# A change to a kernel

A Trainium2 kernel in Tile. Each change is traced through the code before it is run; then its result is given, and at the end why.

## The inputs

From the reference program:

~~~python
D_MODEL = 2048
BATCH = 1
SEQ = 256
DEPTH = 1
DEC_BATCH = 8
DEC_SEQ = 4
PAST_LEN = 256
PAGE_SIZE = 128
D_RNN = D_MODEL // 2
RNN_BLOCKS = 8
RNN_BLK = D_RNN // RNN_BLOCKS
RNN_CONV = 4
LRU_C = 8.0
HEAD_DIM = 128
D_ATT = D_MODEL // 2
N_HEADS = D_ATT // HEAD_DIM
N_KV = 2
HPG = N_HEADS // N_KV
KV_W = 2 * N_KV * HEAD_DIM
CMP_BLOCK = 32
CMP_STRIDE = 16
SLC_BLOCK = 64
TOPK = 8
WINDOW = 512
WIN_Q_BLOCK = 128
D_FF = 3 * D_MODEL
FFN_CONV = 3
D_IN = 2 * D_RNN + D_ATT + 3 * KV_W + 3 * N_HEADS + 2 * D_MODEL
RMS_EPS = 1e-6
NEG = -1e30
FORCE = 1e9
kernel_name = 'hawk_nsa_convffn_step'
~~~

The reference program's inputs, by name, type and shape:

~~~text
x_prompt: float32 [1, 256, 2048]
x_sample: float32 [8, 4, 2048]
cache_kv_cmp: float32 [1, 20, 128, 2, 2, 128]
cache_kv_slc: float32 [1, 20, 128, 2, 2, 128]
cache_kv_win: float32 [1, 8, 256, 2, 2, 128]
state_rnn_h: float32 [1, 8, 1024]
state_rnn_conv: float32 [1, 8, 3, 1024]
state_ffn_conv: float32 [1, 8, 2, 6144]
page_table: int32 [8, 2]
norm_mix: float32 [1, 2048]
w_in: float32 [1, 2048, 8728]
rnn_conv_w: float32 [1, 4, 1024]
rnn_conv_b: float32 [1, 1024]
rnn_wa: float32 [1, 8, 128, 128]
rnn_ba: float32 [1, 1024]
rnn_wx: float32 [1, 8, 128, 128]
rnn_bx: float32 [1, 1024]
rnn_lambda: float32 [1, 1024]
cmp_w: float32 [1, 2, 32, 128, 128]
cmp_pos: float32 [1, 2, 32, 128]
w_proj_rnn: float32 [1, 1024, 2048]
w_proj_att: float32 [1, 1024, 2048]
w_out: float32 [1, 2048, 2048]
norm_ffn: float32 [1, 2048]
ffn_w_gate: float32 [1, 2048, 6144]
ffn_w_up: float32 [1, 2048, 6144]
ffn_conv_w: float32 [1, 3, 6144]
ffn_conv_b: float32 [1, 6144]
ffn_w_down: float32 [1, 6144, 2048]
norm_final: float32 [2048]
~~~

## The kernel

This version passes the check below. Parts that the changes do not touch are left out, as marked.

~~~python
import math
from contextlib import ExitStack
import numpy as np
import concourse.bass as bass
import concourse.tile as tile
from concourse import mybir
from concourse._compat import with_exitstack
F32 = mybir.dt.float32
F32R = mybir.dt.float32r
BF16 = mybir.dt.bfloat16
I32 = mybir.dt.int32
AF = mybir.ActivationFunctionType
ALU = mybir.AluOpType
AX = mybir.AxisListType
PSUM = bass.MemoryType.PSUM
P = 128
D = 2048
NP = 256
NB = 8
TS = 4
NS = NB * TS
N = NP + NS
KD = D // P
DR = 1024
RB = DR // P
NH = 8
NG = 2
HPG = NH // NG
DFF = 6144
FB = DFF // P
NPOOL = 20
EPS = 1e-6
BIG = 1e30
SC = 1.0 / math.sqrt(P)
RW = 3 + NP + NB * (3 + TS)
RC = RW - 3
FW = 2 + NP + NB * (2 + TS)
FC = FW - 2
RS = 320
SLOPE = [2.0 ** -(h + 1) for h in range(NH)]
V_GM, V_GF, V_GL = 0, 16, 32
V_CW, V_CB, V_BA, V_BX, V_LAM = 48, 80, 88, 96, 104
V_FW, V_FB = 112, 256
V_N = 304
C_ID, C_NDP, C_NDC, C_CM, C_SL = 0, 128, 512, 544, 576
C_NDS, C_NDSC, C_SLR, C_REP, C_MP, C_RM = 584, 872, 1000, 1002, 1130, 1134
C_N = 1142
def constants():
# ... lines 49 to 51 left out
    for o, t0, n in ((0, 0, 128), (128, 128, 256)):
        d = (t[:, None] + t0) - np.arange(n)[None, :]
        c[:, C_NDP + o:C_NDP + o + n] = np.where(d >= 0, -d, -BIG)
    for tb in range(2):
        n = np.arange(16)
        d = (t[:, None] + tb * 128) - (16 * n + 31)[None, :]
        ok = (d >= 0) & (n < 15)[None, :]
        c[:, C_NDC + 16 * tb:C_NDC + 16 * tb + 16] = np.where(ok, -d, -BIG)
        c[:, C_CM + 16 * tb:C_CM + 16 * tb + 16] = ok
    c[:, C_SL:C_SL + 8] = np.array(SLOPE)[None, :]
    b, p, s = t // 16, (t // 4) % 4, t % 4
    c[:, C_NDS:C_NDS + 256] = -(256 + s[:, None] - np.arange(256)[None, :])
    kb, ks = np.arange(NS) // TS, np.arange(NS) % TS
    ok = (b[:, None] == kb[None, :]) & (ks[None, :] <= s[:, None])
    c[:, C_NDS + 256:C_NDS + 288] = np.where(ok, -(s[:, None] - ks[None, :]), -BIG)
    kb, kn = t // 16, t % 16
    ok = (b[:, None] == kb[None, :]) & (kn < 15)[None, :]
    c[:, C_NDSC:C_NDSC + 128] = np.where(ok, -(256 + s[:, None] - (16 * kn + 31)[None, :]), -BIG)
    for g in range(NG):
        c[:, C_SLR + g] = np.array(SLOPE)[g * HPG + p]
# ... lines 72 to 76 left out
def body(ctx, tc, a, o):
    nc = tc.nc
    V, S, G, T = nc.vector, nc.scalar, nc.gpsimd, nc.tensor
    ctx.enter_context(tc.manual_schedule())
    cst = ctx.enter_context(tc.tile_pool(name="cst", bufs=1))
    wt = ctx.enter_context(tc.tile_pool(name="wt", bufs=3))
    hp = ctx.enter_context(tc.tile_pool(name="hp", bufs=1))
    tmp = ctx.enter_context(tc.tile_pool(name="tmp", bufs=2))
    ps = ctx.enter_context(tc.tile_pool(name="ps", bufs=2, space=PSUM))
    def bank(tag, bufs):
        return lambda: ps.tile([P, 512], F32, tag=tag, name="ps_" + tag, bufs=bufs)
    psg, pss, pst, pso, psb = bank("g", 2), bank("s", 2), bank("t", 1), bank("o", 1), bank("b", 2)
    def pool(name, side="left", bufs=1):
        cm = tc.tile_pool(name=name, bufs=bufs, side=side, reuse_waits="tile")
        return cm, cm.__enter__()
    def close(cm):
        cm.__exit__(None, None, None)
    def w_tiles(src, shape=(8, P)):
        raw = wt.tile([P, *shape], F32, tag="raw", name="raw", bufs=4)
        if src is not None:
            nc.sync.dma_start(raw, src)
        return raw
    def w_parts(raw):
        shape = list(raw.shape)
        wh = wt.tile(shape, F32R, tag="wh", name="wh", bufs=3)
        wl = wt.tile(shape, F32R, tag="wl", name="wl", bufs=3)
        return wh, wl
# ... lines 104 to 107 left out
    GN = len(srcs) - 1
# ... lines 109 to 118 left out
    def load_w():
        i = at_[0]
        at_[0] += 1
        while len(ready) < min(i + 3, len(srcs)):
# ... lines 123 to 126 left out
            if n == GN:
                w = wt.tile([P, KD, 64], F32R, tag="wh", name="wg2", bufs=3)
                V.memset(w[:, :, 24:32].bitcast(F32), 0.0)
                ready.append((w[:, :, 0:24], w[:, :, 32:56], w))
            else:
                ready.append(w_parts(raws[n]))
            split(*ready[n][:2], raws[n])
        return ready[i]
    def split(hi, lo, src, eng=V):
        S.activation(hi, src, AF.Copy)
        eng.tensor_sub(lo, src, hi.bitcast(F32))
    def split3(part, src):
        rest = ap.tile([P, 512], F32, tag="rest", name="rest", bufs=2)
        shape = part(0).shape
        r = rest[:, :int(np.prod(shape[1:]))]
        if len(shape) == 3:
            r = r.rearrange("p (a b) -> p a b", b=shape[2])
        elif len(shape) == 4:
            r = r.rearrange("p (a b c) -> p a b c", b=shape[2], c=shape[3])
        S.activation(part(0), src, AF.Copy)
        yield r
        S.activation(part(1), r, AF.Copy)
        V.tensor_sub(part(2), r, part(1))
    def mm3(out, wh, wl, xh, xl, first, last):
        T.matmul(out, wh, xh, start=first, stop=False)
        T.matmul(out, wh, xl, start=False, stop=False)
        T.matmul(out, wl, xh, start=False, stop=last)
    def unit(out, n, xh, xl):
        for i in range(n):
            wh, wl = load_w()
            for k in range(8):
                kk = 8 * i + k
                mm3(out, wh[:, k], wl[:, k], xh[:, kk], xl[:, kk], kk == 0, kk == 8 * n - 1)
            if i < n - 1:
                yield
    late = []
    def run(gens, side=None):
        n = 0
        for g in gens:
            old, late[:] = late[:], []
            for _ in g:
                for f in old:
                    f()
                old, late[:] = late[:], []
                for f in (side or {}).get(n, ()):
                    f()
                n += 1
            late[:] = old + late
    vec = cst.tile([P, V_N], F32, name="vec")
    cs = cst.tile([P, C_N], F32, name="cs")
    ones = cst.tile([P, P], F32, name="ones")
    V.memset(ones, 1.0)
    mhalf = cst.tile([P, 4], F32, name="mhalf")
    V.memset(mhalf, -0.5)
    warm = tmp.tile([P, 4], F32, tag="rt", name="warm", bufs=1)
    ident = cs[:, C_ID:C_ID + P]
    def vcol(c, j):
        return vec[:, c + j:c + j + 1]
    def rows(pool, k, name, off, tag=None):
        t = pool.tile([P, k, RS], F32R, tag=tag or name, name=name)
        return t[:, :, off:off + N]
    hh = rows(hp, KD, "hh", 0)
    gap = hp.tile([P, 48], F32, tag="gap", name="gap")
    hl = rows(hp, KD, "hl", 8)
    def norm_in(x, gcol, hi, lo):
        S.activation(hi, x, AF.Copy, scale=gcol)
        V.scalar_tensor_tensor(lo, x, gcol, hi.bitcast(F32), op0=ALU.mult, op1=ALU.subtract)
    def squares(acc, x, first):
        if first:
            G.tensor_mul(acc[:, :N], x, x)
        else:
            sq = tmp.tile([P, N], F32, tag="sx", name="sq", bufs=2)
            G.tensor_mul(sq, x, x)
            G.tensor_add(acc[:, :N], acc[:, :N], sq)
    def new_acc():
        acc = tmp.tile([P, 384], F32, tag="cv", name="acc")
        V.memset(acc[:, N:], 0.0)
        return acc
    def rms_sum(q, acc, first, last):
        for tb in range(3):
            T.matmul(q[:, tb:tb + 1], acc[:, tb * P:(tb + 1) * P], ones[:, 0:1], start=first and tb == 0, stop=last,
                     skip_group_check=True)
    def rms_root(q):
        ms = tmp.tile([P, 4], F32, tag="ms", name="ms", bufs=1)
        V.tensor_scalar(ms[:, :3], q[:, :3], 1.0 / D, EPS, op0=ALU.mult, op1=ALU.add)
        rt = tmp.tile([P, 4], F32, tag="rt", name="rt", bufs=1)
        G.tensor_tensor(rt[:, :3], ms[:, :3], mhalf[:, :3], op=ALU.pow)
        return rt
    def rms_bcast(rt):
        q = pss()
        for tb in range(3):
            n = min(P, N - tb * P)
            T.matmul(q[:, tb * P:tb * P + n], rt[:, tb:tb + 1].to_broadcast([P, P]), ident[:, :n], start=True, stop=True)
        return q
    def rms_rows(q):
        rb = tmp.tile([P, N], F32, tag="rb", name="rb", bufs=1)
        S.activation(rb, q[:, :N], AF.Copy)
        return rb
    def wake(q, n):
        for _ in range(n):
            T.matmul(q[:, :P], ones, ones, start=True, stop=True)
    zcm, zp = pool("zp")
    q_sb = zp.tile([P, NH, N], F32, name="q_sb")
    xcm, xp = pool("xp", side="right")
    acc = new_acc()
    acc2 = q_sb[:, 0:2]
# ... lines 233 to 235 left out
    def x_load(c):
        xc = xp.tile([P, 2, N], F32, tag="xc", name="xc", bufs=3)
        raw = w_tiles(None)
        for k0, k1 in ((0, 1), (1, 2)) if c < 2 else ((0, 2),):
            nc.sync.dma_start(xc[:, k0:k1], a["x"][:, 2 * c + k0:2 * c + k1])
            (nc.sync if c + k0 else nc.scalar).dma_start(raw[:, 4 * k0:4 * k1], a["wkc"][c][:, 4 * k0:4 * k1])
        if c == 5:
            nc.sync.dma_start(vec[:, KD:], a["vec"][:, KD:])
            nc.sync.dma_start(cs, a["cst"])
        return xc, raw
    def x_squares(c, xc):
        i = 0 if c == 0 else 2 + 2 * (c % 2)
        sq = q_sb[:, i:i + 2]
        S.activation(sq, xc, AF.Square)
        return sq
    prev = None
    for c in range(8):
        xc, raw = x_load(c)
        if c == 0:
            S.activation(warm, mhalf, AF.Copy)
        wh, wl = w_parts(raw)
        for k2 in range(2):
            k = 2 * c + k2
            if c == 0:
                w4 = slice(4 * k2, 4 * k2 + 4)
                V.tensor_copy(wh[:, w4], raw[:, w4])
                norm_in(xc[:, k2], vcol(V_GM, k), hh[:, k], hl[:, k])
                V.tensor_sub(wl[:, w4], raw[:, w4], wh[:, w4].bitcast(F32))
                continue
            norm_in(xc[:, k2], vcol(V_GM, k), hh[:, k], hl[:, k])
            if c == 1:
                w4 = slice(4 * k2, 4 * k2 + 4)
                split(wh[:, w4], wl[:, w4], raw[:, w4])
            elif k2 == 0:
                split(wh, wl, raw)
        if prev is not None and c > 1:
            V.tensor_add(acc2, acc2, prev)
        prev = x_squares(c, xc)
        for k2 in range(2):
            k = 2 * c + k2
            if c == 0:
                for n, (w, x) in enumerate(((wh, hh), (wh, hl), (wl, hh))):
                    for j in range(4):
                        T.matmul(kz[j][:, :N], w[:, 4 * k2 + j], x[:, k], start=k == 0 and n == 0, stop=False)
            else:
                for j in range(4):
                    mm3(kz[j][:, :N], wh[:, 4 * k2 + j], wl[:, 4 * k2 + j], hh[:, k], hl[:, k], False, k == KD - 1)
    close(xcm)
    ycm, yp = pool("yp")
    kcm, kp = pool("kp", side="right")
    kv = [(yp if i else kp).tile([P, 4, N], F32, name=f"kv{i}") for i in range(3)]
    gt = yp.tile([56, N], F32, name="gt")
    kc = [yp.tile([P, NG, 9, 16], F32, name=f"kc{c}") for c in range(2)]
    yh = yp.tile([P, RB, N], F32R, name="yh")
    yl = yp.tile([P, RB, N], F32R, name="yl")
    rcm, rp = pool("rp", side="right")
    xr = rp.tile([P, RB, RW], F32, name="xr")
    gr = rp.tile([P, RB, N], F32, name="gr")
    st = rp.tile([P, RB, NB, 3], F32, name="st")
    h0 = rp.tile([P, RB, NB], F32, name="h0")
    A = rp.tile([P, RB, RW], F32, name="A")
    B = rp.tile([P, RB, RW], F32, name="B")
    C = rp.tile([P, RB, RW], F32, name="C")
    orn = rp.tile([P, RB, 36], F32, name="orn")
    nc.sync.dma_start(st, a["rcs"])
    nc.sync.dma_start(h0, a["rh0"])
    rb = None
    def samp(t):
        return t[:, :, 3 + NP:].rearrange("p k (b t) -> p k b t", t=3 + TS)
    def ptok(t):
        return t.rearrange("p (b t) -> p b t", t=TS)
# ... lines 307 to 310 left out
    def xr_out(j, q):
        V.tensor_mul(xr[:, j, 3:3 + NP], q[:, :NP], rb[:, :NP])
        V.tensor_mul(xs[:, j, :, 3:], ptok(q[:, NP:N]), ptok(rb[:, NP:]))
    qx = [psg(), psg()]
    lam = vec[:, V_LAM:V_LAM + 8]
    lt = [rp.tile([P, 8], F32, name=f"lt{i}") for i in range(6)]
    sp4 = rp.tile([P, 8], F32, name="sp4")
    mone = rp.tile([P, 1], F32, name="mone")
    V.memset(mone, -1.0)
    def r_lam0():
        V.tensor_scalar(lt[0], lam, -1.0, None, op0=ALU.mult)
        V.tensor_tensor(lt[1], lam, lt[0], op=ALU.min)
        S.activation(lt[2], lt[1], AF.Exp)
    def r_lam1():
        V.tensor_scalar(lt[3], lt[2], 2.0, None, op0=ALU.add)
        V.reciprocal(lt[3], lt[3])
        V.tensor_mul(lt[3], lt[3], lt[2])
        V.tensor_mul(lt[4], lt[3], lt[3])
        V.tensor_scalar(lt[5], lt[4], 1.0 / 19.0, None, op0=ALU.mult)
        for n in (17, 15, 13, 11, 9, 7, 5, 3):
            V.scalar_tensor_tensor(lt[5], lt[5], 1.0 / n, lt[4], op0=ALU.add, op1=ALU.mult)
        V.scalar_tensor_tensor(lt[5], lt[5], 1.0, lt[3], op0=ALU.add, op1=ALU.mult)
        V.tensor_scalar(lt[0], lt[0], 0.0, 4.0, op0=ALU.max, op1=ALU.mult)
        V.scalar_tensor_tensor(sp4, lt[5], 8.0, lt[0], op0=ALU.mult, op1=ALU.add)
# ... lines 335 to 355 left out
    pt_i = cst.tile([1, 2 * NB], I32, name="pt_i")
    nc.sync.dma_start(pt_i, a["pt"])
    pages = []
    def page(i):
        return bass.ds(pages[i], 1)
    def unit_xr(j):
        q = psg()
        yield from unit(q[:, :N], 2, hh, hl)
        xr_out(j, q)
        yield
    def unit_gr(j):
        q = psg()
        yield from unit(q[:, :N], 2, hh, hl)
        V.tensor_mul(gr[:, j], q[:, :N], rb)
        yield
    def unit_q(j):
        q = psg()
        yield from unit(q[:, :N], 2, hh, hl)
        V.scalar_tensor_tensor(q_sb[:, j], q[:, :N], SC / SLOPE[j], rb, op0=ALU.mult, op1=ALU.mult)
        yield
    def unit_kv(br, j):
        q = psg()
        yield from unit(q[:, :N], 2, hh, hl)
        V.tensor_mul(kv[br][:, j], q[:, :N], rb)
        if j == 3:
            nc.gpsimd.dma_start(o[f"kv{br}"], kv[br])
        yield
    cvs = {}
    def r_conv0(j):
        cv = tmp.tile([P, RC], F32, tag="cv", name="cv")
        S.activation(cv, xr[:, j, 3:3 + RC], AF.Identity, scale=vcol(V_CW + 24, j), bias=vcol(V_CB, j))
        wab = rp.tile([P, 2, P], F32, tag="wab", name="wab", bufs=2)
        nc.gpsimd.dma_start(wab, a["wab"][j])
        cvs[j] = cv, wab
    def r_conv1(j):
        cv = cvs[j][0]
        for w in range(3):
            V.scalar_tensor_tensor(cv, xr[:, j, w:w + RC], vcol(V_CW + 8 * w, j), cv, op0=ALU.mult, op1=ALU.add)
    def r_parts(j):
        cv, wab = cvs[j]
        cvp = [rp.tile([P, RC], F32R, tag=f"cv{i}", name=f"cv{i}", bufs=2) for i in range(2)]
        wp = [rp.tile([P, 2, P], F32R, tag=f"wab{i}", name=f"wab{i}", bufs=2) for i in range(2)]
        split(*cvp, cv, G)
        split(*wp, wab, G)
        cvs[j] = cv, wp, cvp
    def r_gate0(j):
        cv, wp, cvp = cvs[j]
        q = pss(), pss()
        for i in range(2):
            mm3(q[i][:, :RC], wp[0][:, i], wp[1][:, i], *cvp, True, True)
        cvs[j] = cv, *q
    def r_gate1(j):
        cv, pr, pi = cvs[j]
        S.activation(A[:, j, :RC], pr[:, :RC], AF.Sigmoid, bias=vcol(V_BA, j))
        S.activation(C[:, j, :RC], pi[:, :RC], AF.Sigmoid, bias=vcol(V_BX, j))
        S.activation(A[:, j, :RC], A[:, j, :RC], AF.Tanh, scale=sp4[:, j:j + 1])
        G.tensor_mul(C[:, j, :RC], C[:, j, :RC], cv)
        G.tensor_scalar(B[:, j, :RC], A[:, j, :RC], 1.0, None, op0=ALU.add)
    def r_gate2(j):
        V.reciprocal(B[:, j, :RC], B[:, j, :RC])
    def r_gate3(j):
        S.activation(B[:, j, :RC], B[:, j, :RC], AF.Identity, scale=2.0, bias=mone)
    def r_sqrt(j):
        S.activation(A[:, j:j + 2, :RC], A[:, j:j + 2, :RC], AF.Sqrt)
    def r_gelu(j):
        S.activation(gr[:, j:j + 2], gr[:, j:j + 2], AF.Gelu_apprx_tanh)
    def r_scan0(j):
        V.scalar_tensor_tensor(A[:, j, :RC], B[:, j, :RC], 1.0, A[:, j, :RC], op0=ALU.add, op1=ALU.mult)
        V.tensor_mul(A[:, j, :RC], A[:, j, :RC], C[:, j, :RC])
    def r_scan1(j):
        V.tensor_tensor_scan(C[:, j, :NP], B[:, j, :NP], A[:, j, :NP], 0.0, op0=ALU.mult, op1=ALU.add)
    def r_samples():
        for t in range(TS):
            pv = h0 if t == 0 else samp(C)[:, :, :, t - 1]
            V.tensor_mul(samp(C)[:, :, :, t], samp(B)[:, :, :, t], pv)
            V.tensor_add(samp(C)[:, :, :, t], samp(C)[:, :, :, t], samp(A)[:, :, :, t])
        G.tensor_copy(orn[:, :, 0:1], C[:, :, NP - 1:NP])
        G.tensor_copy(orn[:, :, 1:9], samp(C)[:, :, :, TS - 1])
        G.tensor_copy(orn[:, :, 9:12], xr[:, :, NP:NP + 3])
        for j in range(RB):
            G.tensor_copy(orn[:, j, 12:36].rearrange("p (b t) -> p b t", t=3), xs[:, j, :, TS:TS + 3])
        nc.gpsimd.dma_start(o["rnn"], orn)
    def r_out0(j):
        y = gr[:, j]
        V.tensor_mul(y[:, :NP], C[:, j, :NP], y[:, :NP])
        V.tensor_mul(ptok(y[:, NP:]), samp(C)[:, j, :, 0:TS], ptok(y[:, NP:]))
    def r_out1(j):
        split(yh[:, j], yl[:, j], gr[:, j])
    side = {}
    def at(n, f, *args):
        side.setdefault(n, []).append(lambda: f(*args))
    for j in range(RB):
        for i, f in ((0, r_conv0), (1, r_conv1), (2, r_parts), (3, r_gate0), (4, r_gate1), (6, r_gate2), (7, r_gate3)):
# ... lines 449 to 457 left out
    at(37, r_samples)
    run([unit_xr(j) for j in range(2, RB)] + [unit_gr(j) for j in range(RB)] + [unit_q(j) for j in range(NH)], side)
    close(rcm)
    ccm, cp = pool("cp", side="right")
    zero = cp.tile([P, 2], F32R, name="zero")
    V.memset(zero.bitcast(F32), 0.0)
    pos = cp.tile([P, 2, 32], F32, name="pos")
    nc.gpsimd.dma_start(pos, a["pos"])
    def cmp_load(c, b):
        if not pages:
            pages.extend(nc.sync.value_load(pt_i[0:1, i:i + 1], min_val=0, max_val=NPOOL - 1) for i in range(2 * NB))
        sg = cp.tile([P, 2, 16, 16], F32, tag="sg", name="sg", bufs=8)
        for pg in range(2):
            nc.sync.dma_start(sg[:, pg], a["cmp"][page(2 * b + pg), c].rearrange("o p l n -> (o p) l n"))
        sgs[c, b] = sg
    sgs, chs = {}, {}
    def cmp_rows(t, b):
        return t[:, :, 2:290].rearrange("p l (a x s) -> p a l x s", a=2, s=9)[:, :, :, :, b]
    def cmp_prompt(t, g):
        return t[:, :, 2:290].rearrange("p l (n g s) -> p l n g s", g=2, s=9)[:, :, :, g, 8]
    def cmp_tiles(c, lh):
        ch = cp.tile([P, 8, 292], F32R, tag="ch", name="ch", bufs=2)
        cl = cp.tile([P, 8, 292], F32R, tag="cl", name="cl", bufs=2)
        l0 = 8 * lh
        for g in range(NG):
            split(cmp_prompt(ch, g), cmp_prompt(cl, g),
                  kv[0][:, c * 2 + g, :NP].rearrange("p (n l) -> p l n", l=16)[:, l0:l0 + 8, :])
        for k in range(2):
            for g in range(2):
                split(ch[:, :, 290 * k + g], cl[:, :, 290 * k + g], pos[:, c, 16 * k + l0:16 * k + l0 + 8])
        chs[c, lh] = ch, cl
    def cmp_split(c, lh, b):
        (ch, cl), sg = chs[c, lh], sgs[c, b]
        split(cmp_rows(ch, b), cmp_rows(cl, b), sg[:, :, 8 * lh:8 * lh + 8, :])
# ... lines 492 to 506 left out
                yield
    def cmp_out(c, pc):
        pb = tmp.tile([P, 2], F32, tag="pb", name="pb")
        V.tensor_copy(pb, pc[:, 0:2])
        V.tensor_add(pb, pc[:, 272:274], pb)
        for g in range(NG):
            V.tensor_scalar(kc[c][:, g, :, 0:15], pc[:, 2:272].rearrange("p (n g s) -> p s n g", s=9, g=2)[:, :, :, g],
                            pb[:, 0:1], None, op0=ALU.add)
    def unit_gn():
        w = load_w()[2]
        q = psg()
        for k in range(KD):
            T.matmul(q[:56, :N], w[:, k, 0:56], hh[:, k], start=k == 0, stop=False)
            T.matmul(q[:56, :N], w[:, k, 0:56], hl[:, k], start=False, stop=k == KD - 1)
        V.tensor_mul(gt, q[:56, :N], rb[:56])
        yield
    V.memset(kc[0], 0.0)
    V.memset(kc[1], 0.0)
    side = {}
    at(0, cmp_tiles, 0, 0)
    at(1, cmp_tiles, 0, 1)
    for b in range(NB):
        at(b, cmp_load, 0, b)
        at(3 + b, cmp_split, 0, 0, b)
        at(3 + b, cmp_split, 0, 1, b)
        at(8 + b, cmp_load, 1, b)
    at(13, cmp_tiles, 1, 0)
    at(17, cmp_tiles, 1, 1)
    for b in range(NB):
        at(14 + b // 2, cmp_split, 1, 0, b)
        at(18 + b // 2, cmp_split, 1, 1, b)
    run([unit_kv(1, j) for j in range(4)] + [unit_kv(2, 0), unit_kv(2, 1), unit_cmp(0), unit_kv(2, 2), unit_kv(2, 3),
                                             unit_gn(), unit_cmp(1)], side)
    close(ccm)
    close(kcm)
    mcm, mp = pool("mp", side="right")
    mA = mp.tile([P, KD, N], F32, name="mA")
    acm, ap = pool("ap")
    def unit_gate(w, j):
        q = psg()
        yield from unit(q[:, :N], 2, hh, hl)
        th = tmp.tile([P, N], F32, tag="th", name="th")
        V.tensor_mul(th, q[:, :N], rb)
        S.activation(th, th, AF.Tanh, scale=0.5)
        return th
    def part_a(j):
        th = yield from unit_gate(a["wga"], j)
        yield
        q = psg()
        yield from unit(q[:, :N], 1, yh, yl)
        V.scalar_tensor_tensor(mA[:, j], th, 1.0, q[:, :N], op0=ALU.add, op1=ALU.mult)
        yield
    gts = ap.tile([P, 3, 24], F32, name="gts")
    gs = ap.tile([P, 6], F32, name="gs")
    def p_gates():
        gq = pst()
        V.memset(gts, 0.0)
        for tb in range(3):
            n = min(P, N - tb * P)
            T.transpose(gq[:n, tb * 64:tb * 64 + 56], gt[:, tb * P:tb * P + n], ident[:56, :56])
        for tb in range(3):
            n = min(P, N - tb * P)
            S.activation(gts[:n, tb], gq[:n, tb * 64:tb * 64 + 24], AF.Copy)
            V.tensor_add(gts[:n, tb], gq[:n, tb * 64 + 32:tb * 64 + 56], gts[:n, tb])
        S.activation(gts, gts, AF.Tanh, scale=0.5)
        V.tensor_scalar(gts, gts, 0.5, 0.5, op0=ALU.mult, op1=ALU.add)
    def p_rows():
        gq = pst()
        T.matmul(gq[:, :24], cs[:NS, C_REP:C_REP + P], gts[:NS, 2], start=True, stop=True)
        so = tmp.tile([P, NB, 16], F32, tag="sx", name="so", bufs=2)
        gsr = so.rearrange("p a b -> p (a b)")[:, :24].rearrange("p (x h) -> p x h", h=HPG)
        V.tensor_mul(gsr, gq[:, :24].rearrange("p (x h) -> p x h", h=HPG),
                     cs[:, C_MP:C_MP + HPG].unsqueeze(1).to_broadcast([P, 6, HPG]))
        V.tensor_reduce(gs, gsr, axis=AX.X, op=ALU.add)
    qs = ap.tile([P, NG, NB, 16], F32, name="qs")
    qr = ap.tile([P, NG, NB, 3, 16], BF16, name="qr")
    def p_queries():
        for g in range(NG):
            V.tensor_copy(qs[:, g].rearrange("p b (h t) -> p b h t", t=TS),
                          q_sb[:, g * HPG:(g + 1) * HPG, NP:].rearrange("p h (b t) -> p b h t", t=TS))
    def p_queries3():
        for g in range(NG):
            for r in split3(lambda x: qr[:, g, :, x], qs[:, g]):
                V.tensor_sub(r, qs[:, g], qr[:, g, :, 0])
    vn = ap.tile([P, 2, NG, 2, P], F32, name="vn")
    vs = ap.tile([NS, 2, NG, P], F32, name="vs")
    def p_values(br, g):
        q = psb()
        for tb in range(2):
            T.transpose(q[:, tb * P:(tb + 1) * P], kv[br][:, 2 + g, tb * P:(tb + 1) * P], ident)
        T.transpose(q[:NS, 256:384], kv[br][:, 2 + g, NP:], ident)
        S.activation(vn[:, br - 1, g], q[:, :256].rearrange("p (b e) -> p b e", b=2), AF.Copy)
        S.activation(vs[:, br - 1, g], q[:NS, 256:384], AF.Copy)
    vcs = ap.tile([P, NG, P], F32, name="vcs")
    vcp = ap.tile([P, NH, P], F32, name="vcp")
    def p_cmp_copy():
        vr = pct[:, :P].rearrange("p (h n) -> p h n", n=16)
        for h in range(NH):
            G.tensor_copy(vr[:, h], kc[1][:, h // HPG, 8])
    def p_cmp_values():
        vr = pct[:, :P].rearrange("p (h n) -> p h n", n=16)
        q = pss()
        for g in range(NG):
            T.transpose(q[:, P + g * P:2 * P + g * P], kc[1][:, g, 0:8].rearrange("p b n -> p (b n)"), ident)
        T.transpose(q[:, 0:P], vr.rearrange("p h n -> p (h n)"), ident)
        rest = ap.tile([P, 512], F32, tag="rest", name="vc", bufs=2)
        S.activation(rest[:, :P], q[:, :P], AF.Copy)
        G.tensor_mul(vcp, rest[:, :P].unsqueeze(1).to_broadcast([P, NH, P]),
                     cs[:, C_RM:C_RM + NH].unsqueeze(2).to_broadcast([P, NH, P]))
        S.activation(vcs, q[:, P:3 * P].rearrange("p (g e) -> p g e", g=2), AF.Copy)
    pcs = ap.tile([P, 2, NH, 16], F32, name="pcs")
    t16 = ap.tile([P, 2, NH], F32, name="t16")
    pct = ap.tile([P, NP], F32, name="pct")
    def p_cmp_score(h0):
        if h0 == 0:
            sx["pc"] = pss()
        for h in range(h0, h0 + 2):
            for tb in range(2):
                T.matmul(sx["pc"][:, tb * 128 + h * 16:tb * 128 + h * 16 + 16], q_sb[:, h, tb * P:(tb + 1) * P],
                         kc[0][:, h // HPG, 8], start=True, stop=True)
    def p_cmp_soft():
        q = sx["pc"]
        for tb in range(2):
            V.tensor_add(pcs[:, tb], q[:, tb * 128:tb * 128 + 128].rearrange("p (h n) -> p h n", n=16),
                         cs[:, C_NDC + 16 * tb:C_NDC + 16 * tb + 16].unsqueeze(1).to_broadcast([P, NH, 16]))
        V.tensor_reduce(t16, pcs, axis=AX.X, op=ALU.max)
        for tb in range(2):
            G.tensor_sub(pcs[:, tb], pcs[:, tb], t16[:, tb].unsqueeze(2).to_broadcast([P, NH, 16]))
            G.tensor_mul(pcs[:, tb], pcs[:, tb], cs[:, C_SL:C_SL + 8].unsqueeze(2).to_broadcast([P, NH, 16]))
    def p_cmp_exp():
        S.activation(pcs, pcs, AF.Exp)
    def p_cmp_mask():
        def rows(tb):
            return cs[:, C_CM + 16 * tb:C_CM + 16 * tb + 16].unsqueeze(1).to_broadcast([P, NH, 16])
        for tb in range(2):
            G.tensor_mul(pcs[:, tb], pcs[:, tb], rows(tb))
    def p_cmp_norm():
        V.tensor_reduce(t16, pcs, axis=AX.X, op=ALU.add)
        V.tensor_scalar(t16, t16, 1e-30, None, op0=ALU.max)
        V.reciprocal(t16, t16)
        V.tensor_mul(t16, t16, gts[:, 0:2, 0:8])
        for tb in range(2):
            G.tensor_mul(pcs[:, tb], pcs[:, tb], t16[:, tb].unsqueeze(2).to_broadcast([P, NH, 16]))
    def p_cmp_turn():
        q = pss()
        for tb in range(2):
            T.transpose(q[:, tb * P:(tb + 1) * P], pcs[:, tb].rearrange("p h n -> p (h n)"), ident)
        S.activation(pct, q[:, :NP], AF.Copy)
    def soft0(key, sp, segs, nd, scale, gates):
        pr = ap.tile([P, 384], F32, tag="pr", name="pr", bufs=5)
        both = ap.tile([P, 4], F32, tag="mx", name="mx", bufs=5)
        mx, sm = both[:, 0:2], both[:, 2:4]
        for i, (s0, s1) in enumerate(segs):
            V.tensor_tensor_reduce(pr[:, s0:s1], sp[:, s0:s1], nd[:, s0:s1], 1.0, -3e38, op0=ALU.add, op1=ALU.max,
                                   accum_out=mx[:, i:i + 1])
        V.tensor_scalar(mx[:, :len(segs)], mx[:, :len(segs)], scale, -1.0, op0=ALU.mult, op1=ALU.mult)
        sx[key] = pr, mx, sm, segs, scale, gates
    def soft1(key):
        pr, mx, sm, segs, scale, gates = sx[key]
        for i, (s0, s1) in enumerate(segs):
            S.activation(pr[:, s0:s1], pr[:, s0:s1], AF.Exp, scale=scale, bias=mx[:, i:i + 1], accum_out=sm[:, i:i + 1])
    def soft2(key):
        pr, mx, sm, segs, scale, gates = sx[key]
        n = len(segs)
        V.tensor_scalar(sm[:, :n], sm[:, :n], 1e-30, None, op0=ALU.max)
        V.reciprocal(sm[:, :n], sm[:, :n])
        V.tensor_mul(sm[:, :n], sm[:, :n], gates)
    def soft3(key):
        pr, mx, sm, segs, scale, gates = sx[key]
        for i, (s0, s1) in enumerate(segs):
            S.activation(pr[:, s0:s1], pr[:, s0:s1], AF.Copy, scale=sm[:, i:i + 1])
    sx, pts, heads, pTs = {}, {}, {}, {}
    def h_score(h, br):
        g = h // HPG
        sp = pss()
        kT = kv[br][:, g]
        T.matmul(sp[:, 0:128], q_sb[:, h, 0:P], kT[:, 0:P], start=True, stop=True)
        T.matmul(sp[:, 128:384], q_sb[:, h, P:NP], kT[:, 0:NP], start=True, stop=True)
        soft0((h, br), sp, ((0, 128), (128, 384)), cs[:, C_NDP:C_NDP + 384], SLOPE[h], gts[:, 0:2, br * 8 + h])
    def h_turn(h, br):
        q = pst()
        for i in range(3):
            T.transpose(q[:, i * P:(i + 1) * P], sx[h, br][0][:, i * P:(i + 1) * P], ident)
        pTs[h, br] = ap.tile([P, 384], F32, tag="pT", name="pT", bufs=2)
        S.activation(pTs[h, br], q[:, :384], AF.Copy)
    def h_value(h, br):
        g = h // HPG
        if br == 1:
            heads[h] = pso()
        ot, pT = heads[h], pTs[h, br]
        T.matmul(ot[:, :NP], vn[:, br - 1, g, 0], pT[:, 0:NP], start=br == 1, stop=False)
        T.matmul(ot[:, P:NP], vn[:, br - 1, g, 1], pT[:, NP:384], start=False, stop=False)
        if br == 2:
            T.matmul(ot[:, :NP], vcp[:, h], pct, start=False, stop=True)
            S.activation(q_sb[:, h, :NP], ot[:, :NP], AF.Copy)
    def kslc(t, b):
        for pg in range(2):
            nc.sync.dma_start(t[:, pg], a["slk"][page(2 * b + pg)].rearrange("o p g t -> (o p) g t"))
    def vslc(t, b):
        for pg in range(2):
            nc.sync.dma_start(t[:, pg], a["slv"][page(2 * b + pg)].rearrange("o p g t -> (o p) g t"))
    def kwin(t, b):
        nc.sync.dma_start(t, a["wik"][b])
    def vwin(t, b):
        nc.sync.dma_start(t, a["wiv"][b])
    def s_load(kind, load, b):
        sx["raw", kind, b] = ap.tile([P, 2, NG, P], F32, tag="kt", name="kt", bufs=2)
        load(sx["raw", kind, b], b)
    def s_parts0(kind, b):
        raw = sx["raw", kind, b]
        k3 = ap.tile([P, 3, 2, NG, P], BF16, tag="k3", name="k3", bufs=3)
        g = split3(lambda x: k3[:, x], raw)
        G.tensor_sub(next(g), raw, k3[:, 0])
        sx[kind, b] = k3, g
    def s_parts1(kind, b):
        k3, g = sx[kind, b]
        for _ in g:
            pass
    def s_key(br, b):
        if b == 3:
            sx["ss"] = ap.tile([P, NG, 2, NB, 16], F32, tag="ss", name="ss")
        if b % 4 == 0:
            sx["s"] = [psb(), psb()]
        k3 = sx[f"k{br}", b][0]
        for g in range(NG):
            sT = sx["s"][g][:, :384].rearrange("p (a b x r) -> p a b x r", a=2, b=4, x=3)
            for pg in range(2):
                for x in range(3):
                    T.matmul(sT[:, pg, b % 4], k3[:, x, pg, g], qr[:, g, b], start=x == 0, stop=x == 2)
        if b % 4 == 3:
            for g in range(NG):
                sT = sx["s"][g][:, :384].rearrange("p (a b x r) -> p a b x r", a=2, b=4, x=3)
                V.tensor_reduce(sx["ss"][:, g, :, b - 3:b + 1], sT.rearrange("p a b x r -> p a b r x"), axis=AX.X,
                                op=ALU.add)
    def s_soft(br, g):
        ss = sx["ss"][:, g].rearrange("p a b r -> p (a b r)")
        sp = pss()
        for pg in range(2):
            T.transpose(sp[:, pg * P:(pg + 1) * P], ss[:, pg * P:(pg + 1) * P], ident)
        T.matmul(sp[:, 256:288], qs[:, g].rearrange("p b r -> p (b r)"), kv[br][:, g, NP:], start=True, stop=True)
        soft0(("p", br, g), sp, ((0, 288),), cs[:, C_NDS:C_NDS + 288], cs[:, C_SLR + g:C_SLR + g + 1],
              gs[:, br * 2 + g:br * 2 + g + 1])
    def s_turn(br, g):
        pr = sx["p", br, g][0]
        q = pss()
        for pg in range(2):
            T.transpose(q[:, pg * P:(pg + 1) * P], pr[:, pg * P:(pg + 1) * P], ident)
        T.transpose(q[:NS, 256:384], pr[:, 256:288], ident)
        pT = ap.tile([P, 2, NB, 3, 16], BF16, tag=f"pTs{br}{g}", name="pTs")
        pN = ap.tile([NS, NB, 16], F32, tag=f"pNs{br}{g}", name="pNs")
        src = q[:, :256].rearrange("p (a b r) -> p a b r", a=2, r=16)
        gen = split3(lambda x: pT[:, :, :, x], src)
        r = next(gen)
        V.tensor_copy(pN, q[:NS, 256:384].rearrange("p (b r) -> p b r", r=16))
        V.tensor_sub(r, src, pT[:, :, :, 0])
        pts[br, g] = (pT, pN, gen)
    def s_turn1(br, g):
        for _ in pts[br, g][2]:
            pass
    def s_cmp_soft(g):
        sp = pss()
        T.matmul(sp[:, :P], qs[:, g].rearrange("p b r -> p (b r)"), kc[0][:, g, 0:8].rearrange("p b n -> p (b n)"),
                 start=True, stop=True)
        soft0(("c", g), sp, ((0, 128),), cs[:, C_NDSC:C_NDSC + P], cs[:, C_SLR + g:C_SLR + g + 1], gs[:, g:g + 1])
    pcT = ap.tile([P, NG, NB, 16], F32, name="pcT")
    def s_cmp_turn():
        qt = pss()
        for g in range(NG):
            T.transpose(qt[:, g * P:(g + 1) * P], sx["c", g][0][:, :P], ident)
        V.tensor_copy(pcT, qt[:, :256].rearrange("p (g b r) -> p g b r", g=2, r=16))
    def s_first():
        sx["o"] = [psb()[:, :384].rearrange("p (b x r) -> p b x r", b=NB, x=3) for _ in range(NG)]
        for g in range(NG):
            ot = sx["o"][g]
            T.matmul(ot[:, :, 0], vcs[:, g], pcT[:, g], start=True, stop=False, skip_group_check=True)
            T.matmul(ot[:, :, 0], vs[:, 0, g], pts[1, g][1], start=False, stop=False, skip_group_check=True)
    def s_first2():
        for g in range(NG):
            T.matmul(sx["o"][g][:, :, 0], vs[:, 1, g], pts[2, g][1], start=False, stop=False, skip_group_check=True)
    def s_value(br, b):
        v3 = sx[f"v{br}", b][0]
        for g in range(NG):
            for pg in range(2):
                for x in range(3):
                    T.matmul(sx["o"][g][:, b], v3[:, x, pg, g], pts[br, g][0][:, pg, b], start=False,
                             stop=br == 2 and pg == 1 and x == 2, skip_group_check=True)
    def s_last():
        for g in range(NG):
            dst = q_sb[:, g * HPG:(g + 1) * HPG, NP:].rearrange("p h (b t) -> p b h t", t=TS)
            so = tmp.tile([P, NB, 16], F32, tag="sx", name="so", bufs=2)
            S.activation(so, sx["o"][g][:, :, 2], AF.Copy)
            V.tensor_add(so, sx["o"][g][:, :, 1], so)
            V.tensor_add(dst, sx["o"][g][:, :, 0].rearrange("p b (h t) -> p b h t", t=TS),
                         so.rearrange("p b (h t) -> p b h t", t=TS))
    side = {}
    at(0, p_queries)
    at(0, p_values, 1, 0)
    at(1, p_values, 1, 1)
    at(0, p_gates)
    at(1, p_queries3)
    at(2, p_values, 2, 0)
    at(3, p_values, 2, 1)
    for i in range(4):
        at(i, p_cmp_score, 2 * i)
    at(3, p_cmp_soft)
    at(3, p_cmp_copy)
    at(4, p_rows)
    at(5, p_cmp_exp)
    at(6, p_cmp_mask)
    at(6, p_cmp_values)
    at(8, p_cmp_norm)
    at(10, p_cmp_turn)
    for br, kind, load, n in ((1, "k1", kslc, 1), (2, "k2", kwin, 11), (1, "v1", vslc, 26), (2, "v2", vwin, 34)):
        for b in range(NB):
            m = n + b + (b // 4 if kind[0] == "k" else 0)
            at(m + 5, s_key if kind[0] == "k" else s_value, br, b)
    for i in range(2 * NH):
        n, h, br = 4 + int(i * 2.5), i // 2, 1 + i % 2
        at(n, h_score, h, br)
        at(n + 1, soft1, (h, br))
        at(n + 2, soft2, (h, br))
        at(n + 3, soft3, (h, br))
        at(n + 5, h_turn, h, br)
        at(n + 6, h_value, h, br)
    for g in range(NG):
        for n, key, first, last in ((15 + 2 * g, ("p", 1, g), (s_soft, 1, g), (s_turn, 1, g)),
                                    (25 + 2 * g, ("p", 2, g), (s_soft, 2, g), (s_turn, 2, g)),
                                    (7 + g, ("c", g), (s_cmp_soft, g), None)):
            at(n, *first)
            at(n + 1, soft1, key)
            at(n + 2, soft2, key)
            at(n + 3, soft3, key)
            if last:
                at(n + 5, *last)
                at(n + 6, s_turn1, *last[1:])
    at(12, s_cmp_turn)
    side.setdefault(30, []).insert(0, s_first)
    side.setdefault(38, []).insert(0, s_first2)
    for br, kind, load, n in ((1, "k1", kslc, 1), (2, "k2", kwin, 11), (1, "v1", vslc, 26), (2, "v2", vwin, 34)):
        for b in range(NB):
            m = n + b + (b // 4 if kind[0] == "k" else 0)
            at(m + 3, s_parts1, kind, b)
            at(m + 2, s_parts0, kind, b)
            at(m + 1, s_load, kind, load, b)
    at(46, s_last)
    run([part_a(j) for j in range(KD)], side)
    close(acm)
    close(ycm)
    fcm, fp = pool("fp", side="right")
    x2 = fp.tile([P, KD, N], F32, name="x2")
    fco = fp.tile([P, FB, 18], F32, name="fco")
    for c in range(4):
        nc.gpsimd.dma_start(x2[:, 4 * c:4 * c + 4], a["x"][:, 4 * c:4 * c + 4])
    fst = fp.tile([P, FB, 2 * NB], F32, name="fst")
    nc.gpsimd.dma_start(fst, a["fst"])
    ucm, up = pool("up")
    mh = rows(up, KD, "mh", 32)
    ml = rows(up, KD, "ml", 24)
    oh = rows(up, NH, "oh", 32)
    ol = rows(up, NH, "ol", 24)
    def o_parts():
        for h in range(NH):
            split(oh[:, h], ol[:, h], q_sb[:, h])
    def part_b(j):
        th = yield from unit_gate(a["wgb"], j)
        yield
        q = psg()
        yield from unit(q[:, :N], 1, oh, ol)
        m = tmp.tile([P, N], F32, tag="sx", name="m", bufs=2)
        V.scalar_tensor_tensor(m, th, 1.0, q[:, :N], op0=ALU.add, op1=ALU.mult)
        G.tensor_add(m, m, mA[:, j])
        late.append(lambda: split(mh[:, j], ml[:, j], m))
        yield
    run([part_b(j) for j in range(KD)], {0: [o_parts]})
    h2h = rows(hp, KD, "h2h", 0, "hh")
    h2l = rows(hp, KD, "h2l", 8, "hl")
    acc = new_acc()
    def unit_o(j):
        q = psg()
        yield from unit(q[:, :N], 2, mh, ml)
        V.scalar_tensor_tensor(x2[:, j], q[:, :N], 0.5, x2[:, j], op0=ALU.mult, op1=ALU.add)
        late.append(lambda: o_next(j))
        yield
    def o_next(j):
        norm_in(x2[:, j], vcol(V_GF, j), h2h[:, j], h2l[:, j])
        squares(acc, x2[:, j], j == 0)
    run([unit_o(j) for j in range(KD)])
    close(ucm)
    close(zcm)
    gcm, gp = pool("gp")
    gh = rows(gp, FB // 2, "gh", 32)
    gl = rows(gp, FB // 2, "gl", 24)
    def ffn_gate(f, qg):
        u = tmp.tile([P, FW], F32, tag="sx", name="u", bufs=2)
        us = u[:, 2 + NP:].rearrange("p (b t) -> p b t", t=2 + TS)
        G.memset(u[:, 0:2], 0.0)
        if 8 <= f < 8 + NB:
            nc.gpsimd.dma_start(o["win"][f - 8], a["win"][f - 8])
        G.tensor_copy(us[:, :, 0:2], fst[:, f].rearrange("p (b t) -> p b t", t=2))
        V.tensor_mul(u[:, 2:2 + NP], qg[:, :NP], rb[:, :NP])
        V.tensor_mul(us[:, :, 2:], ptok(qg[:, NP:N]), ptok(rb[:, NP:]))
        cv = tmp.tile([P, FW], F32, tag="cv", name="cv")
        S.activation(cv[:, :FC], u[:, 2:2 + FC], AF.Identity, scale=vcol(V_FW + 96, f), bias=vcol(V_FB, f))
        G.tensor_copy(fco[:, f, 0:2], u[:, NP:NP + 2])
        G.tensor_copy(fco[:, f, 2:18].rearrange("p (b t) -> p b t", t=2), us[:, :, TS:TS + 2])
        late.append(lambda: ffn_conv(f, u, cv))
        return cv
    def ffn_conv(f, u, cv):
        for w in range(2):
            V.scalar_tensor_tensor(cv[:, :FC], u[:, w:w + FC], vcol(V_FW + 48 * w, f), cv[:, :FC], op0=ALU.mult, op1=ALU.add)
        S.activation(cv[:, :FC], cv[:, :FC], AF.Gelu_apprx_tanh)
    def ffn_up(i, qu, cv):
        t = tmp.tile([P, N], F32, tag="th", name="t")
        V.tensor_mul(t, qu[:, :N], rb)
        V.tensor_mul(t[:, :NP], t[:, :NP], cv[:, :NP])
        V.tensor_mul(ptok(t[:, NP:]), ptok(t[:, NP:]), cv[:, 2 + NP:].rearrange("p (b t) -> p b t", t=2 + TS)[:, :, 0:TS])
        late.append(lambda: split(gh[:, i], gl[:, i], t))
    def unit_ffn(f, i):
        qg = psg()
        yield from unit(qg[:, :N], 2, h2h, h2l)
        cv = ffn_gate(f, qg)
        yield
        qu = psg()
        yield from unit(qu[:, :N], 2, h2h, h2l)
        ffn_up(i, qu, cv)
        yield
    def flush():
        for f in late:
            f()
        late.clear()
    q0 = psg()
    g = unit(q0[:, :N], 2, h2h, h2l)
    next(g)
    flush()
    for _ in g:
        pass
    qn = pst()
    rms_sum(qn, acc, True, True)
    rt = rms_root(qn)
    q1 = psg()
    g = unit(q1[:, :N], 2, h2h, h2l)
    next(g)
    qb = rms_bcast(rt)
    for _ in g:
        pass
    rb = rms_rows(qb)
    cv = ffn_gate(0, q0)
    flush()
    ffn_up(0, q1, cv)
    def unit_d(hf, j, post):
        q = psg()
        yield from unit(q[:, :N], 3, gh, gl)
        V.tensor_add(x2[:, j], q[:, :N], x2[:, j])
        if post:
            post(j)
        yield
    run([unit_ffn(f, f) for f in range(1, FB // 2)])
    run([unit_d(0, j, None) for j in range(KD)])
    run([unit_ffn(f, f - FB // 2) for f in range(FB // 2, FB)])
    nc.gpsimd.dma_start(o["ffn"], fco)
    acc = new_acc()
    ex = tmp.tile([P, 384], F32, tag="cv", name="ex")
    V.memset(ex[:, N:], 0.0)
    def post(j):
        if j == KD - 1:
            S.activation(ex[:, :N], x2[:, j], AF.Square)
        else:
            squares(acc, x2[:, j], j == 0)
        S.activation(x2[:, j], x2[:, j], AF.Copy, scale=vcol(V_GL, j))
    run([unit_d(1, j, post) for j in range(KD)])
    qn = pst()
    rms_sum(qn, acc, True, False)
    rms_sum(qn, ex, False, True)
    wake(psg(), 5)
    rt = rms_root(qn)
    q = rms_bcast(rt)
    rb = rms_rows(rms_bcast(rt))
    for n, (eng, j0, j1) in enumerate(((V, 0, 1), (V, 1, 2), (V, 2, 3), (G, 3, 4), (V, 4, 6), (G, 6, 7), (V, 7, 9), (V, 9, 11),
                                       (G, 11, 12), (V, 12, 14), (V, 14, 15), (V, 15, 16))):
        y = x2[:, j0:j1]
        eng.tensor_mul(y, y, (rb if eng is G else q[:, :N]).unsqueeze(1).to_broadcast([P, j1 - j0, N]))
        (nc.sync, nc.scalar)[n % 2].dma_start(o["y"][:, j0:j1], y)
    close(gcm)
    close(fcm)
    close(mcm)
def _ca(v):
    return np.ascontiguousarray(v)
def _blocks(w):
    k, m = w.shape
    return _ca(w.reshape(k // 1024, 8, P, m // P, P).transpose(3, 0, 2, 1, 4))
def _cols(v, n):
    return v.reshape(n, P).T
def pack(i):
    f = {k: np.asarray(v) for k, v in i.items()}
# ... lines 1001 to 1040 left out
OUTS = {
# ... lines 1042 to 1044 left out
def unpack(g):
    y = g["y"].transpose(2, 1, 0).reshape(N, D)
    res = [_ca(y[:NP]).reshape(1, NP, D), _ca(y[NP:]).reshape(NB, TS, D)]
    kv = [g[f"kv{i}"].transpose(2, 1, 0).reshape(N, 2, NG, P) for i in range(3)]
    p = [_ca(k[:NP]).reshape(1, 1, NP, 2, NG, P) for k in kv]
    s = [_ca(k[NP:]).reshape(1, NB, TS, 2, NG, P) for k in kv]
    s[2] = np.concatenate([g["win"].reshape(1, NB, NP - TS, 2, NG, P), s[2]], 2)
    rn = g["rnn"].transpose(2, 1, 0).reshape(36, DR)
    ff = g["ffn"].transpose(2, 1, 0).reshape(18, DFF)
    p += [_ca(rn[0]).reshape(1, 1, DR), _ca(rn[9:12]).reshape(1, 1, 3, DR), _ca(ff[:2]).reshape(1, 1, 2, DFF)]
    s += [_ca(rn[1:9]).reshape(1, NB, DR), _ca(rn[12:]).reshape(1, NB, 3, DR), _ca(ff[2:]).reshape(1, NB, 2, DFF)]
    return tuple(res + p + s)
def kernel(**inputs):
# ... lines 1058 to 1062 left out
    for name, v in packed.items():
        arrays[f"in_{name}_dram"] = v
        a[name] = nc.dram_tensor(f"in_{name}_dram", v.shape, mybir.dt.from_np(v.dtype), kind="ExternalInput").ap()
    for name, shape in OUTS.items():
        o[name] = nc.dram_tensor(f"out_{name}_dram", shape, F32, kind="ExternalOutput").ap()
# ... lines 1068 to 1072 left out
~~~

## The check

Each version is built for the chip and then run in the instruction-level simulator with its race detector on. The run must end, and the outputs must be finite and agree with the reference within bounds. A version can fail by a data race, a semaphore race, a deadlock, NaN or inf, wrong values, a read of memory that it has not written, or a refusal by the build. The simulator fills memory that was never written with NaN and refuses most reads of bytes that still belong to an earlier tile. Tile gives a tile its slot at its first write; tiles of one tag take their slots in the order in which the code first writes them, while other ready work may be reordered; a deadlock over slots is found when the kernel is built.

## Change 1, to the kernel above

~~~diff
--- before.py
+++ after.py
@@ -653,8 +653,8 @@
             T.transpose(q[:, tb * P:(tb + 1) * P], pcs[:, tb].rearrange("p h n -> p (h n)"), ident)
         S.activation(pct, q[:, :NP], AF.Copy)
     def soft0(key, sp, segs, nd, scale, gates):
-        pr = ap.tile([P, 384], F32, tag="pr", name="pr", bufs=5)
-        both = ap.tile([P, 4], F32, tag="mx", name="mx", bufs=5)
+        pr = ap.tile([P, 384], F32, tag="pr", name="pr", bufs=4)
+        both = ap.tile([P, 4], F32, tag="mx", name="mx", bufs=4)
         mx, sm = both[:, 0:2], both[:, 2:4]
         for i, (s0, s1) in enumerate(segs):
             V.tensor_tensor_reduce(pr[:, s0:s1], sp[:, s0:s1], nd[:, s0:s1], 1.0, -3e38, op0=ALU.add, op1=ALU.max,
@@ -687,7 +687,7 @@
         q = pst()
         for i in range(3):
             T.transpose(q[:, i * P:(i + 1) * P], sx[h, br][0][:, i * P:(i + 1) * P], ident)
-        pTs[h, br] = ap.tile([P, 384], F32, tag="pT", name="pT", bufs=2)
+        pTs[h, br] = ap.tile([P, 384], F32, tag="pT", name="pT", bufs=1)
         S.activation(pTs[h, br], q[:, :384], AF.Copy)
     def h_value(h, br):
         g = h // HPG
@@ -714,7 +714,7 @@
         load(sx["raw", kind, b], b)
     def s_parts0(kind, b):
         raw = sx["raw", kind, b]
-        k3 = ap.tile([P, 3, 2, NG, P], BF16, tag="k3", name="k3", bufs=3)
+        k3 = ap.tile([P, 3, 2, NG, P], BF16, tag="k3", name="k3", bufs=4)
         g = split3(lambda x: k3[:, x], raw)
         G.tensor_sub(next(g), raw, k3[:, 0])
         sx[kind, b] = k3, g
@@ -801,54 +801,56 @@
     side = {}
     at(0, p_queries)
     at(0, p_values, 1, 0)
-    at(1, p_values, 1, 1)
+    at(0, p_values, 1, 1)
     at(0, p_gates)
+    at(0, p_cmp_score, 0)
+    at(0, p_cmp_score, 2)
     at(1, p_queries3)
     at(2, p_values, 2, 0)
-    at(3, p_values, 2, 1)
-    for i in range(4):
-        at(i, p_cmp_score, 2 * i)
+    at(2, p_values, 2, 1)
+    at(2, p_rows)
+    at(2, p_cmp_score, 4)
+    at(2, p_cmp_score, 6)
     at(3, p_cmp_soft)
     at(3, p_cmp_copy)
-    at(4, p_rows)
     at(5, p_cmp_exp)
     at(6, p_cmp_mask)
-    at(6, p_cmp_values)
     at(8, p_cmp_norm)
     at(10, p_cmp_turn)
-    for br, kind, load, n in ((1, "k1", kslc, 1), (2, "k2", kwin, 11), (1, "v1", vslc, 26), (2, "v2", vwin, 34)):
+    samples = ((1, "k1", kslc, 6), (2, "k2", kwin, 14), (1, "v1", vslc, 24), (2, "v2", vwin, 34))
+    for br, kind, load, n in samples:
         for b in range(NB):
-            m = n + b + (b // 4 if kind[0] == "k" else 0)
-            at(m + 5, s_key if kind[0] == "k" else s_value, br, b)
+            at(n + b // 2 * 2 - 2, s_parts1, kind, b)
+    at(4, p_cmp_values)
     for i in range(2 * NH):
-        n, h, br = 4 + int(i * 2.5), i // 2, 1 + i % 2
+        n, h, br = 4 + 2 * (i + i // 4), i // 2, 1 + i % 2
         at(n, h_score, h, br)
         at(n + 1, soft1, (h, br))
         at(n + 2, soft2, (h, br))
         at(n + 3, soft3, (h, br))
-        at(n + 5, h_turn, h, br)
+        at(n + 4, h_turn, h, br)
         at(n + 6, h_value, h, br)
     for g in range(NG):
-        for n, key, first, last in ((15 + 2 * g, ("p", 1, g), (s_soft, 1, g), (s_turn, 1, g)),
-                                    (25 + 2 * g, ("p", 2, g), (s_soft, 2, g), (s_turn, 2, g)),
-                                    (7 + g, ("c", g), (s_cmp_soft, g), None)):
+        for n, key, first, last in ((14 + 2 * g, ("p", 1, g), (s_soft, 1, g), (s_turn, 1, g)),
+                                    (22 + 2 * g, ("p", 2, g), (s_soft, 2, g), (s_turn, 2, g)),
+                                    (6 + 2 * g, ("c", g), (s_cmp_soft, g), None)):
             at(n, *first)
             at(n + 1, soft1, key)
             at(n + 2, soft2, key)
             at(n + 3, soft3, key)
             if last:
-                at(n + 5, *last)
-                at(n + 6, s_turn1, *last[1:])
+                at(n + 4, *last)
+                at(n + 5, s_turn1, *last[1:])
     at(12, s_cmp_turn)
-    side.setdefault(30, []).insert(0, s_first)
-    side.setdefault(38, []).insert(0, s_first2)
-    for br, kind, load, n in ((1, "k1", kslc, 1), (2, "k2", kwin, 11), (1, "v1", vslc, 26), (2, "v2", vwin, 34)):
+    at(24, s_first)
+    at(34, s_first2)
+    for br, kind, load, n in samples:
         for b in range(NB):
-            m = n + b + (b // 4 if kind[0] == "k" else 0)
-            at(m + 3, s_parts1, kind, b)
-            at(m + 2, s_parts0, kind, b)
-            at(m + 1, s_load, kind, load, b)
-    at(46, s_last)
+            m = n + b // 2 * 2
+            at(m, s_key if kind[0] == "k" else s_value, br, b)
+            at(m - 3, s_parts0, kind, b)
+            at(m - 4, s_load, kind, load, b)
+    at(42, s_last)
     run([part_a(j) for j in range(KD)], side)
     close(acm)
     close(ycm)
~~~

### Trace

1. The diff in order.
   - `soft0`: tags `pr` and `mx` in `ap` go from 5 to 4 slots.
   - `h_turn`: tag `pT` goes from 2 slots to 1.
   - `s_parts0`: tag `k3` goes from 3 slots to 4.
   - The prologue of the side table moves: `p_values`, `p_rows`, `p_cmp_score` and `p_cmp_values`.
   - `samples` starts become 6, 14, 24, 34. Samples work in pairs with m = n + b//2*2: load m-4, `s_parts0` m-3, `s_parts1` m-2, key/value m.
   - Heads start at 4+2*(i+i//4), with the turn at +4. `s_soft` groups start at 14/16 and 22/24, `s_cmp_soft` at 6/8, the turn at +4 and `s_turn1` at +5.
   - `s_first` is at 24, `s_first2` at 34, `s_last` at 42.

2. Step count. In `part_a`, `unit(..., 2, ...)` yields once, then comes the bare `yield`; `unit(..., 1, ...)` yields nothing, then the last `yield`. That gives 3 per j, so steps 0..47. The latest entry is `h_value` for i=15: n = 4+2*(15+3) = 40, value at 46. The last `s_value` is at 34+6 = 40. Every registered call therefore runs.

3. Space. `pr` loses 1536 bytes per partition, `pT` loses 1536, `k3` gains 3*2*2*128*2 = 3072, and `mx` shrinks by one small tile. The pool does not grow.

4. Tag `pr`, 4 slots. Head starts are 4, 6, 8, 10, 14, 16, 18, 20, 24, 26, 28, 30, 34, 36, 38, 40; the last read is `h_turn` at +4. Does a fifth live tile appear? Within a step the list follows registration, so head i's turn is before head i+2's score.
   - Step 8: i0 turned, i2 written, then c1. Live: i1, c0, i2, c1, which is four.
   - Step 10: i1 turned, i3 written. Four again.
   - Step 12: i2 turned and `s_cmp_turn` reads c0 and c1.
   - Step 16: i4, p(1,0), i5, p(1,1), four. Step 18 turns i4 before i6 is written.
   - Step 26: i8, p(2,0), p(2,1), i9, four; then `s_turn(2,0)`.
   - From 28 on there are at most three.

   Should the slots rotate strictly instead, c1 takes i0's slot, i3 takes i1's, i4 takes c0's (read at 12), i7 takes p(1,0)'s (read at 18), i8 takes p(1,1)'s (read at 20), i10 takes p(2,0)'s (read at 26). Each earlier reader is already written. Four slots suffice either way.

5. Tag `mx`. The last use is `S.activation(... scale=sm...)` in `soft3` at +3, earlier than the `pr` release, and its order of allocation is the same. Step 4's count covers it.

6. Tag `pT`, 1 slot. Head i writes at n+4 and is read at n+6; head i+1 may write at n+6. Which comes first? `at(n + 6, h_value, h, br)` is registered in iteration i, before iteration i+1's `h_turn`. Step 10: `h_value(0,1)` matmuls, then `h_turn(0,2)`, whose `S.activation(pTs...)` waits for matmuls already ahead of it. No cycle. The `pst` bank was likewise emptied by the earlier copy.

7. Tag `k3`, 4 slots. k1 pairs are written at 3, 5, 7, 9 and read at 6, 8, 10, 12. At 5 four are live; at 7 the first pair has been read at 6. Across kinds: k2's first pair at 11 joins k1's last pair (read at 12), four; k2's second is at 13. v1 writes start at 21 after k2's reads at 20; v2's at 31 after v1's at 30.

8. Tag `kt`, 2 slots. Loads are at 2, 4, 6, 8 for k1, and `s_parts0` reads the raw at 3, 5, 7, 9. Only the activation and `G.tensor_sub` read `raw`; `s_parts1` uses `r`. k2 loads start at 10, v1 at 20, v2 at 30. Each pair is consumed before the next load.

9. Tag `rest`, 2 slots, is the tight one, since a pair of `s_parts0` holds both until `s_parts1`.
   - Step 4: could `p_cmp_values` want a third tile before the pair of step 3 is finished? The `s_parts1` loop is registered before `at(4, p_cmp_values)`, so both are released first.
   - Step 18: `s_parts1` of k2 b=6,7 first, then `s_turn(1,0)`; `s_turn1` at 19.
   - Step 20: `s_turn(1,1)`; step 21 lists `s_turn1(1,1)` before v1's `s_parts0`, which is registered last.
   - Step 26: `s_parts1`, then `s_turn(2,0)`; 27: `s_turn1`, then `s_parts0`. Step 28: the same order, ended at 29.
   - `p_queries3` finishes inside step 1.

   Never three unfinished tiles.

10. `ss`, one slot, renamed at b==3. k1 reduces at 8 and 12; `s_soft(1,g)` reads at 14 and 16. k2's b=3 falls at 14+2 = 16. Would `s_soft(1,1)` pick up the new, half-filled tile? It is registered in the g loop, ahead of the sample loop, so it reads the old tile and the reduce waits for those transposes. k2 ends at 20; `s_soft(2,g)` at 22 and 24 finds all of it.

11. PSUM. `psb`: two tiles at step 0, two at step 2, then `s_key` pairs of banks at 6, 10, 14, 18, each pair reduced at 8, 12, 16, 20. `s_first` takes both at 24 and holds them to 42; no `psb` follows. `pss`: `sx["pc"]` is opened at 0 and read by `p_cmp_soft` at 3, with no other `pss` between. `pso`: opened by br 1 and copied out by br 2 before the next head opens. `pst`: `p_gates` 0, `p_rows` 2, `h_turn` from 8.

12. Accumulation. The PSUM page of the Trainium skill says `first_mm` clears the bits of the whole bank. At 24 `s_first` is registered before `s_value(1,0)`, so its `start=True` precedes every other write into that bank, and the x=1,2 columns are overwritten on first touch. `s_first2` at 34 precedes `s_value(2,0)` and uses no start. The score products of step 0 and 2 are each single, start and stop together.

13. Producers before readers. `gts` 0 → `p_rows` 2 → `gs` for `s_cmp_soft` at 6. `vcs`/`vcp` 4. `p_cmp_copy` writes `pct` at 3, read at 4, rewritten by `p_cmp_turn` at 10, read by `h_value(0,2)` at 12. `pcT` 12 → 24. `pts[1,g]` 18, 20 with parts done 19, 21 → 24. `pts[2,g]` 26, 28, done 29 → 34. `vn` for branch 2 at step 2 → 12. `q_sb[:, h, :NP]` is overwritten from 12 on, after the `p_cmp_score` reads at 0 and 2 and that head's own scores. `unit_cmp` is partly left out; anything it left in `late` runs before the side calls of step 0.

14. Weighing. No tag needs more slots than it has, and every consumer is traced after its producer. The riskiest access is the `rest` tile around `p_cmp_values` and `s_turn`; it is closed by registering `at(n + b // 2 * 2 - 2, s_parts1, kind, b)` first and `s_parts0` last. Operand shapes and engines are unchanged. The forecast is a pass.

Verdict before the run: it passes the check (chance of passing: 94 in 100).

### Result

The version passed the check. It also gave the right result on a Trainium2 chip.

## Why change 1 passed

A near version deadlocked:

~~~text
DeadlockException: Deadlock detected!
Tile vc_3744 (needed by I-3745, InstActivation from kernel.py::613) is waiting for a slot of tag 'rest' of pool 'ap' (bufs=2); all of that tag's slots are held by rest_3700, rest_3704.
Tile raw_3810 (needed by I-3811, InstDMACopy from kernel.py::97) is waiting for a slot of tag 'raw' (without tag= or offset=, a tile's tag is its name) of pool 'wt' (bufs=4); all of that tag's slots are held by raw_3591, raw_3654, raw_3707, raw_3767.
Tile ps_s_3853 (needed by I-3854, InstMatmult from kernel.py::768) is waiting for a slot of tag 's' of pool 'ps' (bufs=2); all of that tag's slots are held by ps_s_3740, ps_s_3845.
[cut]
~~~

From that version to this one:

~~~diff
--- before.py
+++ after.py
@@ -814,5 +814,4 @@
     at(3, p_cmp_soft)
     at(3, p_cmp_copy)
-    at(4, p_cmp_values)
     at(5, p_cmp_exp)
     at(6, p_cmp_mask)
@@ -820,4 +819,8 @@
     at(10, p_cmp_turn)
     samples = ((1, "k1", kslc, 6), (2, "k2", kwin, 14), (1, "v1", vslc, 24), (2, "v2", vwin, 34))
+    for br, kind, load, n in samples:
+        for b in range(NB):
+            at(n + b // 2 * 2 - 2, s_parts1, kind, b)
+    at(4, p_cmp_values)
     for i in range(2 * NH):
         n, h, br = 4 + 2 * (i + i // 4), i // 2, 1 + i % 2
@@ -846,5 +849,4 @@
             m = n + b // 2 * 2
             at(m, s_key if kind[0] == "k" else s_value, br, b)
-            at(m - 2, s_parts1, kind, b)
             at(m - 3, s_parts0, kind, b)
             at(m - 4, s_load, kind, load, b)
~~~

The easiest place to break is tag `rest` of pool `ap`, with two slots. `split3` takes a tile, and a sample's tile is last used by the `tensor_sub` that `s_parts1` resumes. Samples now run in pairs, so the two `s_parts0` calls of step 3 hold both slots. At step 4 `p_cmp_values` writes a third tile, named `vc`.

In the near version `at(4, p_cmp_values)` was registered before the closing sample loop with `at(m - 2, s_parts1, kind, b)`. Both calls fell in step 4, with the release traced after the request. The message says exactly this: `vc_3744`, needed by an `InstActivation`, waits while `rest_3700` and `rest_3704` hold the tag. The `raw` and `ps_s` waits likely follow from that stall.

The passing version registers `at(n + b // 2 * 2 - 2, s_parts1, kind, b)` ahead of `at(4, p_cmp_values)`. The same loop also precedes the registrations of `s_turn`, which opens a `rest` tile at steps 18, 20, 26 and 28; at 18, 26 and 28 an `s_parts1` pair is due too. By the code, the near order would have met those next (not run).

The trace in hindsight. The forecast was right. Step 9 decided it: it asked whether `p_cmp_values` could want a third `rest` tile at step 4 and closed that on registration order, which is what the near run confirms. It also covered `s_turn` at 18, 20, 26 and 28. Recounting the `pr`, `pT`, `k3`, `kt`, `ss` and PSUM steps gives the same numbers. The remark in step 13 about `unit_cmp` and `late` rested on left-out lines. The pass settles the doubts over four `pr` slots and one `pT` slot for the build and the simulator; the chip run gave the right result as well.

To carry over. When a schedule table starts running a two-part helper in pairs, list each step's calls in registration order and check that the calls that finish the old tiles come before any other call that opens a tile of the same tag.
